# A change to a kernel

A Trainium2 kernel in raw Bass. Each change is traced through the code before it is run; then its result is given, and at the end why.

## The inputs

From the reference program:

~~~python
D_MODEL = 1024
BATCH = 1
SEQ = 256
DEPTH = 1
A_HEADS = 4
A_HEAD_DIM = 128
A_WIDTH = A_HEADS * A_HEAD_DIM
A_CHUNK = 128
B_WIDTH = 512
B_KERNEL = 31
C_HEADS = 8
C_NOPE = 64
C_ROPE = 32
C_QK_DIM = C_NOPE + C_ROPE
C_VDIM = 64
C_Q_RANK = 384
C_KV_RANK = 256
Q_BLOCK = 128
ROPE_THETA = 10000.0
N_BRANCHES = 3
N_EXPERTS = 16
EXPERT_FF = 1536
CAPACITY_FACTOR = 2
EPS = 1e-6
IN_SIZES = (
    A_WIDTH,
    A_WIDTH,
    A_WIDTH,
    A_WIDTH,
    4 * A_HEADS,
    2 * B_WIDTH,
    C_Q_RANK,
    C_KV_RANK,
    C_ROPE,
    N_BRANCHES * D_MODEL,
)
IN_WIDTH = int(sum(IN_SIZES))
IN_OFFSETS = tuple(int(o) for o in np.cumsum(IN_SIZES)[:-1])
DEPTH_2 = 2
N_A = DEPTH_2 // 2
N_B = DEPTH_2 - N_A
CHUNK = 128
D_GATE = D_MODEL
N_GROUPS = 8
GROUP_DIM = D_GATE // N_GROUPS
N_HEADS = 8
HEAD_DIM = 64
V_DIM = 2 * HEAD_DIM
QK_WIDTH = N_HEADS * 2 * HEAD_DIM
V_WIDTH = N_HEADS * V_DIM
D_FF = int(math.ceil(8 * D_MODEL / 3 / 256) * 256)
_drawn_inputs = setup_inputs
def setup_inputs(seed=0):
    out = dict(first_inputs(seed))
    for name, value in second_inputs(seed + 1).items():
        if name != "x":
            out[name + "_2"] = value
    return out
def setup_inputs(seed=0):
    import zlib
    import numpy as np
    out = dict(_drawn_inputs(seed))
    spreads = {}
    factors = {'a_norm_g': 25.452,
     'conv_ln_g': 19.686,
     'conv_ln_b': 19.896,
     'cq_norm_g': 8.0,
     'ckv_norm_g': 8.0,
     'q_norm_g': 8.0,
     'k_norm_g': 5.775,
     'a_v_norm_2': 66.96,
     'b_norm_2': 11.618,
     'b_lambda_2': 6.084,
     'b_subln_2': 95.764,
     'conv_b': 3.9,
     'ffn_norm_g': 8.0,
     'a_b_sp_2': 23.208,
     'ffn_norm_2': 3.753,
     'a_norm_2': 6.074,
     'kv_norm_2': 2.894}
    for name, (base, spread) in spreads.items():
        noise = np.random.default_rng([zlib.crc32(name.encode()), seed]).standard_normal(out[name].shape)
        drawn = base * np.exp(spread * noise) if base else spread * noise
        out[name] = __import__('jax').numpy.asarray(drawn.astype(out[name].dtype))
    for name, factor in factors.items():
        out[name] = (out[name] * factor).astype(out[name].dtype)
    return out
~~~

## The kernel

This version passes the check below. Parts that the changes do not touch are left out, as marked.

~~~python
import math
from contextlib import ExitStack
import concourse.bass as bass
from concourse import mybir
F32 = mybir.dt.float32
F32R = mybir.dt.float32r
ALU = mybir.AluOpType
ACT = mybir.ActivationFunctionType
AX = mybir.AxisListType
P = 128
SEQ = 256
T = SEQ // P
# ... lines 13 to 24 left out
N_EXP, E_FF = 16, 1536
# ... lines 26 to 63 left out
class Stream:
    def __init__(self, ctx, nc, name, ring, hi_bufs, lo_bufs, width=2048):
        self.width = width
        self.ring, self.slots, self.hi_bufs, self.lo_bufs = ring, ring.shape[1], hi_bufs, lo_bufs
        self.hi = self.lo = None
        self.landed = [ctx.enter_context(nc.semaphore(f"{name}_landed{i}")) for i in range(self.slots)]
# ... lines 70 to 72 left out
        self.used = ctx.enter_context(nc.semaphore(f"{name}_used"))
# ... lines 74 to 94 left out
    def load(self, sp, g):
        if g >= self.slots:
            sp.wait_ge(*self.lows[g - self.slots])
        for off, nk, n, src in self.pieces[g]:
            if self.pitch[g] is None:
                dst = self.ring[:, g % self.slots, off:off + nk * n].rearrange("p (k n) -> p k n", n=n)
            else:
                dst = self.ring[:, g % self.slots, 0:nk * self.pitch[g]].rearrange("p (k n) -> p k n", k=nk)[:, :, off:off + n]
            sp.dma_start(dst, src).then_inc(self.landed[g % self.slots], 16)
    def split_hi(self, act, g):
# ... lines 105 to 107 left out
        act.wait_ge(self.landed[g % self.slots], self.arrive[g])
        if g >= self.hi_bufs:
            act.wait_ge(self.used, g - self.hi_bufs + 1)
        act.activation(self.hi[:, g % self.hi_bufs, 0:n], self.ring[:, g % self.slots, 0:n],
                       ACT.Copy).then_inc(self.hi_ready, 1)
    def split_lo(self, eng, g):
# ... lines 114 to 117 left out
        if g >= self.lo_bufs and self.lo_bufs < self.hi_bufs:
            eng.wait_ge(self.used, g - self.lo_bufs + 1)
        eng.tensor_tensor(self.lo[:, g % self.lo_bufs, 0:n], self.ring[:, g % self.slots, 0:n],
# ... lines 121 to 130 left out
def dense_granule(pe, st, g, outs, hi, lo, k0, n, first, last, turned=None, part=None):
# ... lines 132 to 142 left out
    if end == nk:
        mm.then_inc(st.used, 1)
# ... lines 145 to 158 left out
def turn_tokens(pe, m, src, banks, some=range(DC // 2)):
# ... lines 160 to 182 left out
def row(m, name):
    a, n = ROWS[name]
    return m.rows[:, a:a + n]
# ... lines 186 to 188 left out
def mixer(nc, m, I):
    with ExitStack() as ctx:
        def sb(name, shape, dt=F32):
            return ctx.enter_context(nc.sbuf_tensor("sb_" + name, shape, dt))
        def sem(name):
            return ctx.enter_context(nc.semaphore(name))
        ring = m.mid[:, :].rearrange("p (s n) -> p s n", s=6)
        st = Stream(ctx, nc, "mix", ring[:, :, :], 5, 5, GRAN)
# ... lines 197 to 233 left out
        def early(*shape):
# ... lines 235 to 237 left out
            view = m.ring[:, used_up[0]:used_up[0] + n]
# ... lines 239 to 243 left out
        def late_room(*shape):
# ... lines 245 to 247 left out
            view = m.ring2[0:shape[0], used2[0]:used2[0] + n]
# ... lines 249 to 255 left out
        assert used2[0] == SLOT
# ... lines 257 to 305 left out
        x_in, const_in, rows_in, scale_ready = sem("x_in"), sem("const_in"), sem("rows_in"), sem("scale_ready")
        xhi_ready, xlo_ready = sem("xhi_ready"), sem("xlo_ready")
        dve_step, pool_step = sem("mix_dve_step"), sem("mix_pool_step")
        z_act, z_dve = sem("z_act"), sem("z_dve")
        gates_ready, fabs_ready, fexp_ready, logl_ready = (sem(s) for s in ("gates_ready", "fabs_ready", "fexp_ready", "logl_ready"))
        logf_ready, fcum_ps, ir_ready, irow_ps, irow_ready = (
            sem(s) for s in ("logf_ready", "fcum_ps", "ir_ready", "irow_ps", "irow_ready"))
        csum_ready, crstd_ready, cnorm_ready, cturn_ps, chi_ready, clo_ready = (
            sem(s) for s in ("csum_ready", "crstd_ready", "cnorm_ready", "cturn_ps", "chi_ready", "clo_ready"))
        pad_ready, sig_ready, u_ready, uturn_ps, upad_ready, conv_step = (
            sem(s) for s in ("pad_ready", "sig_ready", "u_ready", "uturn_ps", "upad_ready", "conv_step"))
        ctok_ps, bvar_ready, brstd_ready, bn_ready, bturn_ps, silu_ready, ybhi, yblo = (
            sem(s) for s in ("ctok_ps", "bvar_ready", "brstd_ready", "bn_ready", "bturn_ps", "silu_ready", "ybhi", "yblo"))
        qsq_ready, ksq_ready, hss_ready, hrs_ready, qrope_ready, krope_ready, kh_ready = (
            sem(s) for s in ("qsq_ready", "ksq_ready", "hss_ready", "hrs_ready", "qrope_ready", "krope_ready", "kh_ready"))
        qk_ps, qkT_ready, ib_ps, mneg_ready, decay_ready, emt_ready, score_ps, amat_ready, amT_ps, amT_ready, h_ps, hsum_ready, hrstd_ready, hn_ready, hturn_ps, yahi, yalo = (
            sem(s) for s in ("qk_ps", "qkT_ready", "ib_ps", "mneg_ready", "decay_ready", "emt_ready", "score_ps",
                             "amat_ready", "amT_ps", "amT_ready", "h_ps", "hsum_ready", "hrstd_ready", "hn_ready",
                             "hturn_ps", "yahi", "yalo"))
        cqk_ps, cT_ready, cs_ps, cmx_ready, cexp_ready, prT_ps, prT_ready, co_ps, otok_ready, cturned_ps, ychi, yclo = (
            sem(s) for s in ("cqk_ps", "cT_ready", "cs_ps", "cmx_ready", "cexp_ready", "prT_ps",
                             "prT_ready", "co_ps", "otok_ready", "cturned_ps", "ychi", "yclo"))
        merged_ready, mturn_ps, xnT_act, xnT_dve, x0_squared, x1_ready = (
            sem(s) for s in ("merged_ready", "mturn_ps", "xnT_act", "xnT_dve", "x0_squared", "x1_ready"))
        m.mixer_sems = range(st.landed[0].num, x1_ready.num + 1)
        slots = [(name, i) for name in order for i in range(len(blocks[name]))]
        slots.sort(key=lambda s: blocks[s[0]][s[1]][0])
        at_slot = {s: g for g, s in enumerate(slots)}
# ... lines 334 to 354 left out
        for w in range(C_HEADS // 2):
            for s, off in enumerate(spacing):
                put("v", 3, f"c{s + 1}", w, 6 * w + off)
            put("v", 3, "c2b", w, 6 * w + 1, second=True)
        for h in range(A_HEADS):
            for s, off in enumerate(spacing):
# ... lines 361 to 380 left out
        for g, (name, i) in enumerate(slots):
# ... lines 382 to 399 left out
        parity = {name: i % 2 for i, name in enumerate(order)}
# ... lines 401 to 430 left out
        def _(sp):
            sp.dma_start(m.x[:, :, :], I["x"][0].rearrange("(t p) d -> p t d", p=P)).then_inc(x_in, 16)
            for g in range(n_gran):
                st.load(sp, g)
                if g == LOOK - 1:
                    first = P + 8
                    sp.dma_start(m.consts[:, first:], I["c_consts"][:, first:]).then_inc(rows_in, 16)
                    sp.dma_start(m.rows[:, :], I["v_rows"]).then_inc(rows_in, 16)
                    sp.dma_start(sel[:, :, :], I["c_sel"]).then_inc(rows_in, 16)
                    sp.dma_start(m.wr[:, :, :], I["w_router"][0].rearrange("(k p) n -> p k n", p=P)).then_inc(m.wr_in, 16)
                if g in EARLY_AT:
                    if g == EARLY_AT[0]:
                        sp.wait_ge(yalo, A_HEADS)
                        sp.wait_ge(yclo, C_HEADS // 2)
                        sp.wait_ge(conv_step, 4 * B_TAPS)
                        sp.wait_ge(qrope_ready, 1)
                        sp.dma_start(m.rows[:, 0:CAP], I["c_late"][:, 3 * P:]).then_inc(m.late_in, 16)
                    load_expert(sp, m, I, 0, EARLY_AT.index(g))
            for i in range(RING, RING + 2):
                if i == RING:
                    sp.wait_ge(yblo, 4)
                elif i == RING + 1:
                    sp.wait_ge(merged_ready, 2)
                load_expert(sp, m, I, 0, i)
            load_down(sp, m, I, 0, 0)
            sp.wait_ge(*st.lows[max(g for g in range(n_gran) if g % st.slots < st.slots // 2)])
# ... lines 457 to 462 stand in the diff
        @block.scalar
        def _(act):
            first = P + 8
            act.dma_start(m.consts[:, 0:first], I["c_consts"][:, 0:first]).then_inc(const_in, 16)
            act.dma_start(m.cols[:, :], I["v_cols"]).then_inc(const_in, 16)
            act.wait_ge(pad_ready, 1)
            act.activation(csm[:, 0, 0, 0:1], upad[:, 0, 0:1], ACT.Copy)
            act.wait_ge(const_in, 32)
            norm_hi_act(act, m, 0, NB4, xhi, col(m, "mix"), xhi_ready, 0, range(0, 2))
            st.split_hi(act, 0)
            norm_hi_act(act, m, 0, NB4, xhi, col(m, "mix"), xhi_ready, 0, range(2, 4))
            st.split_hi(act, 1)
            norm_hi_act(act, m, 0, NB4, xhi, col(m, "mix"), xhi_ready, 0, range(4, DC))
            for g in range(2, LOOK):
                st.split_hi(act, g)
            norm_act(act, m, 0)
            act.wait_ge(scale_ready, 1)
            act.wait_ge(m.sumsq_ready, T)
            for what, v in steps:
                if what == "split":
                    st.split_hi(act, v)
                elif what == "evac" and v not in by_dve:
                    b = zbanks(v)
                    n = blocks[v][0][3]
                    act.wait_ge(st.used, last_gran(v) + 1)
# ... lines 488 to 565 left out
                elif what == "m1b":
                    act.wait_ge(mneg_ready, v + 1)
                    for j, (a, n) in enumerate(parts):
# ... lines 569 to 609 left out
                elif what == "b5":
                    act.wait_ge(st.used, last_gran("gt5") + 1)
# ... lines 612 to 634 left out
        def _(pe):
# ... lines 636 to 638 left out
            for what, v in steps:
                if what == "gran":
# ... lines 641 to 659 left out
                    turned_at = {"u0": (xlo_ready, range(1, DC + 1)), "out0": (xlo_ready, range(DC + 1, 2 * DC + 1))}.get(name)
# ... lines 661 to 836 left out
        def _(dve):
# ... lines 838 to 865 left out
            for tab, name in enumerate(("q_g", "k_g")):
                g1, g2 = (row(m, name)[:, C_NOPE + a * 16:C_NOPE + (a + 1) * 16].unsqueeze(1).to_broadcast([P, T, 16]) for a in range(2))
                for i, (trig, g) in enumerate((("cos", g1), ("sin", g2), ("cos", g2), ("sin", g1))):
                    dve.tensor_tensor(turns[:, tab, i, :, :], const(m, trig).rearrange("p (t f) -> p t f", t=T), g, ALU.mult)
            link(dve.tensor_tensor(qk_gain[:, :], col(m, "q_nope"), col(m, "k_nope"), ALU.mult))
            for what, v in steps:
                if what == "split":
                    st.split_lo(dve, v)
                elif what == "evac" and v in ("u0", "u1"):
                    b, j = zbanks(v), int(v[1])
                    dve.wait_ge(st.used, last_gran(v) + 1)
# ... lines 877 to 887 left out
                elif what == "evac" and v in by_dve:
                    b = zbanks(v)
                    dve.wait_ge(st.used, last_gran(v) + 1)
# ... lines 891 to 998 left out
                elif what == "m1":
# ... lines 1000 to 1002 left out
                    for j, (a, n) in enumerate(parts):
# ... lines 1004 to 1012 left out
                elif what == "m2":
                    dve.wait_ge(score_ps, v + 1)
                    dve.wait_ge(emt_ready, v + 1)
                    for j, (a, n) in enumerate(parts):
# ... lines 1017 to 1121 left out
                    pool.tensor_tensor(hst[:, 2, :], hst[:, 1, :], m.half[:, 0:T], ALU.pow).then_inc(hrstd_ready, 1)
                elif what == "b2":
                    pool.wait_ge(bvar_ready, 1)
                    link(pool.tensor_scalar(bvar[:, :], bmv[:, :, 1], EPS, None, ALU.add))
                    pool.tensor_tensor(brstd[:, :], bvar[:, :], m.half[:, 0:T], ALU.pow).then_inc(brstd_ready, 1)
            pool.wait_ge(m.sumsq_ready, 2 * T)
            link(pool.tensor_tensor(m.sumsq[:, :], m.sumsq2[:, 0, :], m.sumsq2[:, 1, :], ALU.add))
            norm_pool(pool, m, 1)
J = P // CAP
FJ = E_FF // J
FB = FJ // P
GK = 2
SLOT = GK * E_FF
RING, RING2, MID = 4, 3, 2
NGU = 8
EARLY = NGU
NS = NGU + 2
PAIRS = (0, 2, 4, 6)
# ... lines 1140 to 1148 stand in the diff
        room = m.ring
    elif u < RING + RING2:
        room, u = m.ring2, u - RING
    elif u < RING + RING2 + MID:
        room, u = m.mid, u - RING - RING2
    else:
        room, u = m.e_ring, u - RING - RING2 - MID
    return room[:, u * SLOT:(u + 1) * SLOT]
def load_expert(sp, m, I, e, i, unit=None):
    w = I["w_e_gate"] if i < 4 else I["w_e_up"]
    r = (i % 4) * SLOT
    src = w[0, e, :, :].rearrange("(p k) n -> p (k n)", p=P)[:, r:r + SLOT]
    sp.dma_start(expert_unit(m, HOME.get(i, i) if unit is None else unit), src).then_inc(m.e_landed[i], 16)
def load_pair(sp, m, I, e, i, spare=False):
    w = I["w_e_gate"] if i < 4 else I["w_e_up"]
    r = (i % 4) * SLOT
    src = w[0, e, :, :].rearrange("(p k) n -> p (k n)", p=P)[:, r:r + 2 * SLOT]
    room, u = (m.spare, 0) if spare else (m.ring, i) if i < RING else (m.ring2, i - RING) if i < NGU - 2 else (m.mid, 0)
    sp.dma_start(room[:, u * SLOT:(u + 2) * SLOT], src).then_inc(m.e_landed[i], 16)
def down_rows(m, o, last=False):
    if o < FB:
        return expert_unit(m, NGU if last else HOME[NGU])[:, o * D:(o + 1) * D]
    return m.e_ring[:, (o - FB) * D:(o - FB + 1) * D]
def turn_hidden(dve, m):
    return dve.transpose(m.hT[:, :, :].rearrange("p b (j c) -> p (b j) c", c=CAP), m.sg[:, :].rearrange("c (p o) -> c o p", o=J * FB))
def load_down(sp, m, I, e, i):
    src = I["w_e_down"][0, e, :, :].rearrange("(p o) n -> p (o n)", p=P)
    if i == 0:
        sp.dma_start(expert_unit(m, HOME[NGU]), src[:, 0:SLOT]).then_inc(m.e_landed[NGU], 16)
    else:
        sp.dma_start(m.e_ring[:, 0:3 * SLOT], src[:, SLOT:]).then_inc(m.e_landed[NGU + 1], 16)
def load_last_rows(sp, m, I, e, i):
    src = I["w_e_down"][0, e, :, :].rearrange("(p o) n -> p (o n)", p=P)
    split = (FB - 1) * J * D
    if i == 0:
        sp.dma_start(expert_unit(m, NGU), src[:, 0:SLOT]).then_inc(m.e_landed[NGU], 16)
        sp.dma_start(m.e_ring[:, 0:split - SLOT], src[:, SLOT:split]).then_inc(m.e_landed[NGU], 16)
    else:
        sp.dma_start(m.e_ring[:, split - SLOT:3 * SLOT], src[:, split:]).then_inc(m.e_landed[NGU + 1], 16)
def experts(nc, m, I, st):
    with ExitStack() as ctx:
        def sb(name, shape, dt=F32):
            return ctx.enter_context(nc.sbuf_tensor("sb_" + name, shape, dt))
        def sem(name):
            return ctx.enter_context(nc.semaphore(name))
# ... lines 1194 to 1196 left out
        LAST = N_EXP - 1
        xn = sb("xn", [P, DC, T, P])
        late = m.rows[:, 0:CAP]
# ... lines 1200 to 1210 left out
        landed = m.e_landed
        smx_ready, exp_ready, aff_ready, affT_ps, rank_ready, rank_ps, hot0_ready, gather_ps, hot_ready, hotg_ready, xn_ready = (
            sem(s) for s in ("smx_ready", "exp_ready", "aff_ready", "affT_ps", "rank_ready", "rank_ps", "hot0_ready", "gather_ps",
                             "hot_ready", "hotg_ready", "xn_ready"))
        dve_step = sem("e_dve_step")
        used, xgs_ready, hotgs_ready, g_ps, gs_ready, sg_ready, h_ready, hT_ready, y0_ps, y_act, y_dve, scattered = (
            sem(s) for s in ("e_used", "xgs_ready", "hotgs_ready", "g_ps", "gs_ready", "sg_ready", "h_ready", "hT_ready",
                             "y0_ps", "y_act", "y_dve", "scattered"))
        gain = col(m, "ffn_pk")
        def by_rows(x):
            return x.rearrange("p (q k) -> p k q", k=DC)
        block = ctx.enter_context(nc.Block())
        @block.sync
        def _(sp):
            def load(e, i):
                sp.wait_ge(used, e * NS + (i + 1 - NS))
                if i < NGU:
                    load_expert(sp, m, I, e, i)
                else:
                    load_down(sp, m, I, e, i - NGU)
            def load_pairs(e, pairs):
                for i in pairs:
# ... lines 1233 to 1244 stand in the diff
            load_pairs(LAST, PAIRS[0:3])
            sp.wait_ge(used, LAST * NS + (NGU + 1 - NS))
            for i in range(NGU - 2, NGU):
                load_expert(sp, m, I, LAST, i, i)
            sp.wait_ge(used, LAST * NS)
            for i in range(2):
                load_last_rows(sp, m, I, LAST, i)
        @block.scalar
        def _(act):
            act.wait_ge(smx_ready, 1)
            for t in range(T):
                ins = act.activation(aff[:, t, :], ps[:, LOGIT, t * N_EXP:(t + 1) * N_EXP], ACT.Exp,
                                     bias=smx[:, 1, t:t + 1], scale=m.rstd[:, t:t + 1], accum_out=ssum[:, 0, t:t + 1])
            ins.then_inc(exp_ready, 1)
            for t in range(T):
                act.activation(xn[:, :, t, :], by_rows(m.x[:, t, :]), ACT.Copy, scale=m.rstd[:, t:t + 1]).then_inc(xn_ready, 1)
            def hidden(e):
                act.wait_ge(used, e * NS + 4)
                act.activation(sg[:, :], ps[:, GATE, 0:FJ], ACT.Silu).then_inc(sg_ready, 1)
# ... lines 1264 to 1268 left out
            hidden(0)
            out(0)
            with act.Fori(1, LAST) as e:
                hidden(e)
                out(e)
            hidden(LAST)
        @block.tensor
        def _(pe):
# ... lines 1277 to 1283 left out
            for t, h in ((1, 1), (0, 0), (0, 1)):
                start_sum(t, h)
            for h in range(WARM):
                pe.matmul(ps[:, GATE, :], m.ident, m.x[:, 0, 0:BANK], start=True, stop=True)
            pe.wait_ge(rank_ready, 1)
            for t in range(T):
                mm = pe.transpose(ps[:, RANK, t * N_EXP:(t + 1) * N_EXP], rank[:, t * P:(t + 1) * P], m.ident[0:N_EXP, 0:N_EXP])
            mm.then_inc(rank_ps, 1)
            def gather(e):
                pe.wait_ge(hot0_ready, e + 1)
                for c in range(DC):
                    for t in range(T):
                        mm = pe.matmul(ps[:, UP, SEQ + c * CAP:SEQ + (c + 1) * CAP], xn[:, c, t, :], hot0[:, t, :],
                                       start=t == 0, stop=t == T - 1)
                mm.then_inc(gather_ps, 1)
            pe.wait_ge(xn_ready, T)
            gather(0)
            def scatter(h):
                for t in range(T):
# ... lines 1303 to 1313 stand in the diff
                        pe.wait_ge(landed[i], e * 16 + 16)
                    for q in range(GK):
                        k = (i % 4) * GK + q
                        for j in range(J):
                            mm = pe.matmul(ps[j * CAP:(j + 1) * CAP, GATE if i < 4 else UP, 0:FJ], xgs[:, k, :],
                                           rows[:, q * E_FF + j * FJ:q * E_FF + (j + 1) * FJ],
                                           start=i in (turn[0], RING) and q == 0, stop=i in (turn[-1], NGU - 1) and q == GK - 1)
                    mm.then_inc(used, 1)
            def out(e):
                pe.wait_ge(h_ready, e + 1)
                gather(e + 1)
                pe.wait_ge(hotgs_ready, e + 1)
                for t in range(T):
                    mm = pe.transpose(ps[:, UP, t * P:(t + 1) * P], hotgs[:, t, :, :].rearrange("p j c -> p (j c)"), m.ident)
                mm.then_inc(g_ps, 1)
                pe.wait_ge(hT_ready, e + 1)
                for i, rows in ((NGU, range(0, FB)), (NGU + 1, range(FB, J * FB))):
                    pe.wait_ge(landed[i], e * 16 + 16)
                    for h in range(2):
                        for o in rows:
                            b, j = o // J, o % J
                            mm = pe.matmul(ps[j * CAP:(j + 1) * CAP, DOWN[h], :], hT[:, b, j * CAP:(j + 1) * CAP],
                                           down_rows(m, o)[:, h * BANK:(h + 1) * BANK], start=b == 0, stop=b == FB - 1)
                        if i == NS - 1 and h == 0:
                            mm.then_inc(y0_ps, 1)
                    mm.then_inc(used, 1)
                pe.wait_ge(gs_ready, e + 1)
                pe.wait_ge(y_act, e + 1)
                scatter(0)
                pe.wait_ge(y_dve, e + 1)
# ... lines 1344 to 1350 stand in the diff
                out(e)
            hidden(LAST, pairs=PAIRS[0:3])
        @block.vector
        def _(dve):
            n_step = [0]
            def link(ins):
                n_step[0] += 1
                ins.then_inc(dve_step, 1)
                dve.wait_ge(dve_step, n_step[0])
            dve.wait_ge(m.rstd_ready, 2)
            link(dve.tensor_reduce(smx[:, 0, :], ps[:, LOGIT, 0:T * N_EXP].rearrange("p (t e) -> p t e", t=T), AX.X, ALU.max))
            dve.scalar_tensor_tensor(smx[:, 1, :], smx[:, 0, :], -1.0, m.rstd[:, :], ALU.mult, ALU.mult).then_inc(smx_ready, 1)
            dve.wait_ge(exp_ready, 1)
            link(dve.reciprocal(ssum[:, 1, :], ssum[:, 0, :]))
            for t in range(T):
                dve.tensor_scalar(aff[:, t, :], aff[:, t, :], ssum[:, 1, t:t + 1], None, ALU.mult).then_inc(aff_ready, 1)
            dve.wait_ge(affT_ps, 1)
            src = ps[0:N_EXP, AFF, 0:SEQ]
# ... lines 1369 to 1395 left out
            def hidden(e):
                dve.wait_ge(sg_ready, e + 1)
                dve.wait_ge(used, e * NS + NGU)
                dve.tensor_tensor(hs[:, :], ps[:, UP, 0:FJ], sg[:, :], ALU.mult).then_inc(h_ready, 1)
            def out(e):
# ... lines 1401 to 1404 left out
                dve.wait_ge(used, e * NS + NS)
                dve.tensor_copy(ysb[:, BANK:], ps[:, DOWN[1], :]).then_inc(y_dve, 1)
            hidden(0)
            out(0)
            with dve.Fori(1, LAST) as e:
                hidden(e)
                out(e)
            hidden(LAST)
        @block.gpsimd
        def _(pool):
# ... lines 1415 to 1424 left out
            with pool.Fori(0, N_EXP - 1) as e:
# ... lines 1426 to 1429 left out
def second_stream(m, ctx, nc, I):
    st = Stream(ctx, nc, "net", m.ring[:, :].rearrange("p (s n) -> p s n", n=2048), 3, 3)
# ... lines 1432 to 1462 left out
def add_to_x(dve, m, st, at, name, banks, h, done=None):
    dve.wait_ge(st.used, at[name][-1] + 1)
# ... lines 1465 to 1469 left out
def gmlp(nc, m, I, st, at, use):
    with ExitStack() as ctx:
        def sb(name, shape, dt=F32):
            return ctx.enter_context(nc.sbuf_tensor("sb_" + name, shape, dt))
        def sem(name):
            return ctx.enter_context(nc.semaphore(name))
        ps = m.ps
        def room(u, n=0):
            return expert_unit(m, u)[:, n:n + 2 * D]
        ut, vt = (room(u).rearrange("p (t d) -> p t d", t=T) for u in (NGU + 1, NGU + 2))
        wsp = room(NGU - 1)[:, 0:D].rearrange("p (q s) -> p q s", q=G_GROUPS)
        gain = room(NGU - 1)[:, D:]
        bst, bmv, bvar, brs = sb("g_bst", [P, T, 2, 6]), sb("g_bmv", [P, T, 2]), sb("g_bvar", [P, T]), sb("g_brs", [P, T])
        tmp = room(NGU + 3).rearrange("p (q t d) -> p q t d", q=G_GROUPS, t=T)
        wsp_in, gain_in, wsp_ready = sem("wsp_in"), sem("gain_in"), sem("wsp_ready")
        z_act, var_ready, rs_ready, v_ready, sp_ps, mix_ready, mixT_ps, mhi, mlo, out_read = (
            sem(s) for s in ("g_z_act", "g_var_ready", "g_rs_ready", "g_v_ready", "sp_ps", "g_mix_ready", "g_mixT_ps",
                             "g_mhi", "g_mlo", "g_out_read"))
        dve_step, tmp_ready = sem("g_dve_step"), sem("g_tmp_ready")
        xhi_ready, xlo_ready = sem("g_xhi_ready"), sem("g_xlo_ready")
        hT_ready, g_ps, gs_ready, y_ps, y_act, y_dve, sum_ps, x_act, x_dve = (
            sem(s) for s in ("g_hT_ready", "g_g_ps", "g_gs_ready", "g_y_ps", "g_y_act", "g_y_dve", "g_sum_ps",
                             "g_x_act", "g_x_dve"))
        GATE, UP, DOWN = 4, 5, (6, 7)
        LAST = N_EXP - 1
# ... lines 1495 to 1503 left out
        def _(sp):
            for g in range(st.slots):
                st.load(sp, g)
            sp.dma_start(wsp[:, :, :], I["w_spT"]).then_inc(wsp_in, 16)
            sp.dma_start(gain[:, :], I["a_v_norm_2"][0].partition_broadcast(P)).then_inc(gain_in, 16)
            for g in range(first + st.slots, last + 1 + st.slots):
                st.load(sp, g)
        @block.scalar
        def _(act):
# ... lines 1513 to 1535 left out
            for i, name in enumerate(order):
# ... lines 1537 to 1543 left out
                act.wait_ge(st.used, at[name][-1] + 1)
# ... lines 1545 to 1547 left out
            for i, g in enumerate(at["go0"] + at["go1"]):
# ... lines 1549 to 1566 left out
        def _(pe):
# ... lines 1568 to 1571 left out
            for i, (rows, idle) in enumerate((((0, 1), 6), ((2,), 1))):
                for _ in range(idle):
                    pe.matmul(ps[:, GATE, :], m.ident, m.x[:, 0, 0:BANK], start=True, stop=True)
                pe.wait_ge(m.e_landed[NGU + i], LAST * 16 + (32, 16)[i])
                for h in range(2):
                    for b in rows:
# ... lines 1578 to 1605 left out
            def turn(half):
# ... lines 1607 to 1614 left out
            for i, name in enumerate(order):
# ... lines 1616 to 1619 left out
                for j, g in enumerate(at[name]):
# ... lines 1621 to 1624 left out
                    for part in ((0, 2), (2, 4)):
                        if name == "u1" and j == 1 and part[0]:
                            turn(0)
                        dense_granule(pe, st, g, [ps[:, b, :] for b in zb(i)], m.xhi, m.xlo, 4 * j, BANK, j == 0, j == 1,
                                      None, part)
            for h in range(2):
                for j, g in enumerate(at[f"go{h}"]):
# ... lines 1632 to 1634 left out
                    for part in ((0, 3), (3, 4)):
                        if h == 0 and j == 0 and part[0]:
                            turn(1)
# ... lines 1638 to 1698 left out
def swiglu(nc, m, I, st, at, l, use, base, finish, out=None):
    with ExitStack() as ctx:
        def sb(name, shape, dt=F32):
            return ctx.enter_context(nc.sbuf_tensor(f"sb_f{l}_" + name, shape, dt))
        def sem(name):
            return ctx.enter_context(nc.semaphore(f"f{l}_" + name))
# ... lines 1705 to 1708 left out
        xhi_ready, xlo_ready, silu_ready, ft_ready, turn_ps, ahi_ready, alo_ready, sums_ready, x_ready = (
            sem(s) for s in ("xhi_ready", "xlo_ready", "silu_ready", "ft_ready", "turn_ps", "ahi_ready", "alo_ready",
                             "sums_ready", "x_ready"))
        final = out is not None
        if final:
            gain_row, gain_in = sb("gain_row", [P, D]), sem("gain_in")
            y, halves, ends = sb("y", [P, T, D]), sb("halves", [P, T, 2]), sb("ends", [P, T, 2])
            half_sum, scaled, first_done, mean_done, end_ready, y_act, y_dve = (
                sem(s) for s in ("half_sum", "scaled", "first_done", "mean_done", "end_ready", "y_act", "y_dve"))
# ... lines 1718 to 1732 left out
        def w_hi(act, i, it):
            g = g0 + i
            n = st.size(g)
            act.wait_ge(st.landed[g % st.slots], shift(it, 16 * len(st.pieces[g])) + st.arrive[g])
            act.wait_ge(st.used, shift(it, ROUND) + (g - st.hi_bufs + 1))
            act.activation(st.hi[:, g % st.hi_bufs, 0:n], st.ring[:, g % st.slots, 0:n], ACT.Copy).then_inc(st.hi_ready, 1)
# ... lines 1739 to 1742 left out
        def w_lo(eng, i, it):
# ... lines 1744 to 1746 left out
            eng.tensor_tensor(st.lo[:, g % st.hi_bufs, 0:n], st.ring[:, g % st.slots, 0:n],
# ... lines 1748 to 1757 left out
        def _(sp):
            def load(i, it):
                g = g0 + i
                lo_done(sp, i - st.slots, it)
                for off, nk, n, src in pieces(i, it):
                    dst = st.ring[:, g % st.slots, off:off + nk * n].rearrange("p (k n) -> p k n", n=n)
                    sp.dma_start(dst, src).then_inc(st.landed[g % st.slots], 16)
            def pieces(i, it):
# ... lines 1766 to 1770 left out
                rows = I["ffn_w_gu_2"][l, k * P:(k + 4) * P, :]
                return [(a * 4 * FW, 4, FW, rows[:, bass.ds(it * (BLOCKS * FW) + (a * D_FF + b * FW), FW)]
                         .rearrange("(k p) n -> p k n", p=P)) for a in range(2)]
            for i in range(st.slots, 3 + ROUND):
                st.load(sp, g0 + i)
            with sp.Fori(0, TURNS - 1) as it:
                for r in range(ROUND):
                    load(3 + ROUND + r, it)
            for i in range(3 + ROUND * TURNS, n_gran):
                st.load(sp, g0 + i)
            for g in range(g0 + n_gran, min(g0 + n_gran + st.slots, len(st.pieces))):
                st.load(sp, g)
# ... lines 1783 to 1789 left out
        def _(act):
# ... lines 1791 to 1796 left out
            def part(b, it):
                i = gu_index(b)
                for r in range(0 if b else 1, 3 if b else 2):
# ... lines 1800 to 1803 left out
                    if r == 1:
                        act.wait_ge(st.used, shift(it, ROUND) + (g0 + i + 2))
# ... lines 1806 to 1813 left out
            with act.Fori(0, TURNS) as it:
# ... lines 1815 to 1831 left out
        def _(pool):
            norm_pool(pool, m, use)
            with pool.Fori(0, TURNS) as it:
# ... lines 1835 to 1850 left out
        def _(pe):
            def gate_up(b, it, js=(0, 1)):
                for j in js:
# ... lines 1854 to 1866 left out
                    mm.then_inc(st.used, 1)
# ... lines 1868 to 1870 left out
            def one_sum(b, t, h):
# ... lines 1872 to 1876 left out
                for k in range(FC):
                    at_, al_ = hi[:, k, t * P:(t + 1) * P], lo[:, k, t * P:(t + 1) * P]
                    for n, (a, w) in enumerate(((at_, whi), (at_, wlo), (al_, whi))):
                        mm = pe.matmul(out, a, w[:, k, hs], start=b == 0 and k == 0 and n == 0, stop=True, skip_group_check=True)
                return mm
            def down(b, it):
                weights_ready(b, it)
                for t in range(T):
                    if b == FN - 2 and t == 1:
                        turn(FN - 1, 0)
# ... lines 1887 to 1890 left out
                mm.then_inc(st.used, 1)
            def last_downs():
# ... lines 1893 to 1895 left out
                turn(FN - 1, 0)
# ... lines 1897 to 1900 left out
                one_sum(FN - 2, 1, 1).then_inc(st.used, 1)
# ... lines 1902 to 1904 left out
                one_sum(FN - 1, 1, 1).then_inc(st.used, 1)
            def turn(b, it):
# ... lines 1907 to 1913 left out
            turn(0, 0)
            gate_up(1, 0, (1,))
            down(0, 0)
            turn(1, 0)
            with pe.Fori(0, TURNS) as it:
                for b in range(2, 2 + BLOCKS):
                    gate_up(b, it)
                    down(b - 1, it)
                    turn(b, it)
# ... lines 1923 to 1929 left out
        def _(dve):
# ... lines 1931 to 1955 left out
            with dve.Fori(0, TURNS) as it:
# ... lines 1957 to 1966 left out
            for t in range(T) if final else ():
                for h in range(2):
                    if 2 * t + h < 3:
                        dve.wait_ge(sums_ready, 2 * t + h + 1)
                    else:
                        dve.wait_ge(st.used, g0 + n_gran)
# ... lines 1973 to 1988 left out
def diff_attention(nc, m, I, st, at, use, base, finish):
    with ExitStack() as ctx:
        def sb(name, shape, dt=F32):
            return ctx.enter_context(nc.sbuf_tensor("sb_" + name, shape, dt))
        def sem(name):
            return ctx.enter_context(nc.semaphore(name))
# ... lines 1995 to 1998 left out
        def mid(*shape):
            n = math.prod(shape)
            view = m.mid[:, used_up[0]:used_up[0] + n]
# ... lines 2002 to 2004 left out
        qt, kt, vt = mid(T, D), mid(T, D), sb("d_v", [P, T, D])
        dist, lam_in_ = sb("dist", [P, 3 * P]), mid(N_LAM)
        lam, lamw = sb("lam", [P, 8]), mid(2 * D_DIM)
        sub = sb("sub", [P, 1])
        qkT, bias = mid(2, SEQ), mid(2, 3 * P)
# ... lines 2010 to 2013 left out
        ost, on = sb("d_ost", [P, 3, T]), mid(T, D_V)
        xhi_ready, xlo_ready, z_act, dist_in, lam_in, dve_step, pool_step = (
            sem(s) for s in ("d_xhi_ready", "d_xlo_ready", "d_z_act", "d_dist_in", "d_lam_in", "d_dve_step", "d_pool_step"))
        lsum_ready, lexp_ready, lam_ready = sem("lsum_ready"), sem("lexp_ready"), sem("lam_ready")
        bias_ready, qk_ps, qkT_ready, s_ps, mx_ready, e_ready, a_ready, aT_ps, aT_ready, o_ps, osum_ready, ors_ready, on_ready, oT_ps, ohi, olo = (
            sem(s) for s in ("bias_ready", "d_qk_ps", "d_qkT_ready", "s_ps", "d_mx_ready", "e_ready", "a_ready", "aT_ps",
# ... lines 2020 to 2041 left out
        def _(sp):
            sp.dma_start(dist[:, :], I["c_late"][:, 0:3 * P]).then_inc(dist_in, 16)
            sp.dma_start(lam_in_[:, :], I["v_lam"]).then_inc(lam_in, 16)
            for g in range(first + st.slots, last + 1 + st.slots):
                st.load(sp, g)
        @block.scalar
        def _(act):
            def evac(name):
                act.wait_ge(st.used, at[name][-1] + 1)
# ... lines 2051 to 2127 left out
        def _(pe):
            def granule(name, j, part=None):
# ... lines 2130 to 2135 left out
                hi, lo = {"q": (m.xhi, m.xlo), "o": (yhi, ylo)}.get(name[0], (khi, klo))
                turned = {"q0": (m.lo_ready, [base + n for n in (1, 2, 3, 4, 5, 6, 9, 10)]),
                          "k0": (m.lo_ready, [base + n for n in (13, 14, 15, 16, 7, 8, 11, 12)])}.get(name)
# ... lines 2139 to 2241 left out
                    link(dve.scalar_tensor_tensor(ratio[:, :], sm[:, s % 2, 0:2], lam[:, 5:6], sm[:, s % 2, 6:8], ALU.mult, ALU.mult))
                    for t in range(T):
                        ins = dve.scalar_tensor_tensor(e[:, 0, spans[t]], e[:, 1, spans[t]], ratio[:, t:t + 1], e[:, 0, spans[t]],
                                                       ALU.mult, ALU.add)
                    ins.then_inc(a_ready, 1)
                if s >= 1:
                    dve.wait_ge(ohi, s)
                    dve.scalar_tensor_tensor(ylo[:, s - 1, :], ps[:, AO, SEQ:], sub[:, 0:1], yhi[:, s - 1, :].bitcast(F32),
                                             ALU.mult, ALU.subtract).then_inc(olo, 1)
                for g in splits[s] if s >= 1 else splits[0][1:]:
                    st.split_lo(dve, first + g)
            add_to_x(dve, m, st, at, "o0", zb("o0"), 0, m.x_half)
            norm_lo_dve(dve, m, use + 1, [0, 1, 2, 3], m.xhi, m.xlo, col(m, "ffn1"), m.hi_ready, m.lo_ready, base + 2 * DC, range(4))
def program(nc, I, out):
    m = Shared()
    with ExitStack() as ctx:
        def sb(name, shape, dt=F32):
            return ctx.enter_context(nc.sbuf_tensor("sb_" + name, shape, dt))
# ... lines 2260 to 2265 stand in the diff
        m.ident, m.half = const(m, "ident"), const(m, "half")
        m.sumsq_ready, m.meansq_ready, m.rstd_ready = sem("sumsq_ready"), sem("meansq_ready"), sem("rstd_ready")
        m.wr, m.wr_in, m.logits_ps = sb("wr", [P, DC, N_EXP]), sem("wr_in"), sem("logits_ps")
        m.sumsq2, m.warm = sb("sumsq2", [P, 2, T]), sb("warm", [P, 1])
        m.xturn_ps, m.out_done = sem("xturn_ps"), sem("out_done")
        m.x_half, m.hi_ready, m.lo_ready = sem("x_half"), sem("hi_ready"), sem("lo_ready")
        m.ring = sb("ring", [P, RING * SLOT])
        m.late_in = sem("late_in")
        m.e_landed = [sem(f"e_landed{i}") for i in range(NS)]
        m.mid = sb("mid", [P, MID * SLOT])
        st, at = second_stream(m, ctx, nc, I)
        with ExitStack() as late:
            def room(name, *shape):
                return late.enter_context(nc.sbuf_tensor("sb_" + name, [P, *shape], F32, side="right"))
            with ExitStack() as first:
                m.ring2 = first.enter_context(nc.sbuf_tensor("sb_ring2", [P, RING2 * SLOT], F32))
                with ExitStack() as under:
                    def below(name, shape, side):
                        return under.enter_context(nc.sbuf_tensor("mix_" + name, [P, *shape], F32R, side=side))
                    m.mix_whi, m.mix_yahi = below("whi", [5, GRAN], "left"), below("yahi", [4, SEQ], "left")
                    m.mix_wlo = below("wlo", [5, GRAN], "right")
                    m.mix_xhi, m.mix_xlo = below("xhi", [DC, SEQ], "right"), below("xlo", [DC, SEQ], "right")
                m.spare = first.enter_context(nc.sbuf_tensor("sb_spare", [P, SPARES * SLOT], F32))
                m.e_ring = room("e_ring", (SPARE - RING - RING2 - MID) * SLOT)
                mixer(nc, m, I)
                m.hotgs, m.sg, m.hT = room("hotgs", T, P // CAP, CAP), room("sg", FJ), room("hT", FB, P)
                a = CONSTS["anti"][0]
                m.gs, m.ysb = m.consts[:, a:a + SEQ], m.xs[:, 1, :]
                experts(nc, m, I, st)
            m.xhi, m.xlo = sb("xhi2", [P, DC, SEQ], F32R), sb("xlo2", [P, DC, SEQ], F32R)
# ... lines 2296 to 2299 left out
        def after_ffn(dve):
            dve.wait_ge(st.used, at["ffn0"] + 3 * FN)
# ... lines 2302 to 2309 left out
_INS = ["x", "w_in", "w_a_out", "w_b_out", "w_uq", "w_ukv", "w_c_out", "w_out", "w_router", "w_e_gate", "w_e_up",
        "w_e_down", "a_w_in_2", "a_v_norm_2", "a_w_out_2", "ffn_w_gu_2", "ffn_w_down_2", "kv_w_2",
        "b_w_q_2", "b_w_o_2", "final_norm_2"]
def constants():
# ... lines 2314 to 2319 left out
    turn = lambda y: y.reshape(T, P, 16).transpose(1, 0, 2).reshape(P, T * 16)
    c = {
# ... lines 2322 to 2324 left out
        "cos": turn(np.cos(ang)), "sin": turn(np.sin(ang)),
# ... lines 2326 to 2332 left out
def arrays_of(inputs):
    import numpy as np
    f = {k: np.asarray(v) for k, v in inputs.items()}
    one = np.ones(P, np.float32)
    vec = {"mix": f["mix_norm_g"], "a_norm": f["a_norm_g"], "conv_w": f["conv_w"], "conv_b": f["conv_b"],
           "ln_g": f["conv_ln_g"], "ln_b": f["conv_ln_b"], "cq": f["cq_norm_g"], "ckv": f["ckv_norm_g"],
           "ffn": f["ffn_norm_g"], "ffn_pk": f["ffn_norm_g"].reshape(P, DC).T, "gmlp": f["a_norm_2"], "ffn0": f["ffn_norm_2"][0], "ffn1": f["ffn_norm_2"][1],
           "kv": f["kv_norm_2"], "bq": f["b_norm_2"], "b_sp": f["a_b_sp_2"], "subln": f["b_subln_2"]}
    for name in ("q", "k"):
        vec[f"{name}_nope"] = np.concatenate([one[:C_ROPE], f[f"{name}_norm_g"].reshape(-1)[:C_NOPE], one[C_QK:]])
    rows = {"b_if": f["b_if"], "q_g": f["q_norm_g"], "k_g": f["k_norm_g"]}
    arrays = {n: np.ascontiguousarray(f[n]) for n in _INS}
    arrays["w_spT"] = np.ascontiguousarray(f["a_w_sp_2"][0].transpose(2, 0, 1))
    arrays["v_cols"] = np.ascontiguousarray(np.concatenate([vec[n].reshape(-1, P).T for n in COLS], 1))
    line = np.concatenate([rows[n].reshape(-1) for n in ROWS])
    arrays["v_rows"] = np.ascontiguousarray(np.broadcast_to(line, (P, N_ROWS)))
    arrays["v_lam"] = np.ascontiguousarray(np.broadcast_to(f["b_lambda_2"].reshape(-1), (P, N_LAM)))
    arrays["c_consts"], arrays["c_sel"], arrays["c_late"] = constants()
    return arrays
def kernel(**inputs):
# ... lines 2353 to 2359 stand in the diff
    program(nc, I, out)
    return run_bass_kernel_spmd(nc, [arrays], core_ids=[0]).results[0]["out"]
~~~

## The check

Each version is built for the chip and then run in the instruction-level simulator with its race detector on. The run must end, and the outputs must be finite and agree with the reference within bounds. A version can fail by a data race, a semaphore race, a deadlock, NaN or inf, wrong values, a read of memory that it has not written, or a refusal by the build. The simulator fills memory that was never written with NaN and refuses most reads of bytes that still belong to an earlier tile. The race detector takes semaphore waits and drains, with what follows from them, as order. Queue order serves between TensorE's matmuls and transposes, except in the row-tile case below; on another engine it does not order a compute instruction's write after an earlier compute instruction's read, whatever the distance. It also counts as data races, when nothing orders them, two engines on one PSUM bank and 32-partition quadrant, reads included; two matmuls from different row tiles of one tiling mode into one bank and quadrant; and two Pool instructions in which different Q7 cores both read or both write the same 16 partitions, the cores being counted from each operand's start partition. A wait on an engine's compute instruction covers its earlier compute instructions. Most reads of SBUF or PSUM bytes last written under another tensor's name are refused, padding included.

## Change 1, to the kernel above

~~~diff
--- before.py
+++ after.py
@@ -457,6 +457,7 @@
             load_expert(sp, m, I, 0, RING + 2)
             sp.wait_ge(*st.lows[max(g for g in range(n_gran) if g % st.slots >= st.slots // 2)])
             load_expert(sp, m, I, 0, RING + 3)
+            load_expert(sp, m, I, 1, 2, EXTRA)
             sp.wait_ge(st.used, n_gran)
             load_down(sp, m, I, 0, 1)
             load_pair(sp, m, I, 1, 0, True)
@@ -1140,9 +1141,14 @@
 TURN0 = (2, 3, 0, 1)
 HOME = {NGU - 2: NGU - 1, NGU - 1: NGU, NGU: NGU - 2}
 SPARE, SPARES = NGU + P // CAP, 2
+EXTRA = SPARE + SPARES
+ROOMS1 = {0: SPARE, 1: SPARE + 1, 2: EXTRA, 3: 2, 4: 3, 5: 4, 6: 5, 7: 7}
+FREED1 = {3: 1, 4: 2, 5: 5, 6: 6, 7: 7}
 LOGIT, AFF, RANK = 0, 6, 7
 WARM = 3
 def expert_unit(m, u):
+    if u == EXTRA:
+        return m.extra[:, :]
     if u >= SPARE:
         return m.spare[:, (u - SPARE) * SLOT:(u - SPARE + 1) * SLOT]
     if u < RING:
@@ -1233,12 +1239,18 @@
                     sp.wait_ge(used, e * NS + (i + 2 - NS))
                     load_pair(sp, m, I, e, i)
             sp.sem_clear(m.mixer_sems)
-            for n, i in enumerate(TURN0[0:2]):
-                sp.wait_ge(used, n + 1)
-                load_expert(sp, m, I, 1, i)
-            for i in range(RING, NS):
+            for i in range(3, NGU):
+                sp.wait_ge(used, FREED1[i])
+                load_expert(sp, m, I, 1, i, ROOMS1[i])
+            for i in range(NGU, NS):
                 load(1, i)
-            with sp.Fori(2, LAST) as e:
+            for i in PAIRS:
+                last_in_rooms = {0: 1, 2: 4, 4: 6, 6: 7}[i]
+                sp.wait_ge(used, NS + last_in_rooms + 1)
+                load_pair(sp, m, I, 2, i)
+            for i in range(NGU, NS):
+                load(2, i)
+            with sp.Fori(3, LAST) as e:
                 load_pairs(e, PAIRS)
                 for i in range(NGU, NS):
                     load(e, i)
@@ -1303,11 +1315,11 @@
                     mm = pe.matmul(ps[:, ACC[2 * t + h], :], gs[:, t * P:(t + 1) * P], ysb[:, h * BANK:(h + 1) * BANK],
                                    start=False, stop=True, skip_group_check=True)
                 mm.then_inc(scattered, 1)
-            def hidden(e, pairs=(), spare=(), turn=range(RING)):
+            def hidden(e, pairs=(), rooms={}, turn=range(RING)):
                 pe.wait_ge(xgs_ready, e + 1)
                 for i in (*turn, *range(RING, NGU)):
                     alone = len(pairs) == 3 and i >= NGU - 2
-                    rows = expert_unit(m, SPARE + i if i in spare else i if alone else HOME.get(i, i))
+                    rows = expert_unit(m, rooms.get(i, i if alone else HOME.get(i, i)))
                     if alone and i == NGU - 1:
                         pe.wait_ge(landed[i], 3 * 16)
                     elif i - 1 not in pairs:
@@ -1344,7 +1356,7 @@
                 scatter(1)
             hidden(0, turn=TURN0)
             out(0)
-            hidden(1, (0,), (0, 1))
+            hidden(1, (0,), ROOMS1)
             out(1)
             with pe.Fori(2, LAST) as e:
                 hidden(e, pairs=PAIRS)
@@ -2260,6 +2272,7 @@
         def sem(name):
             return ctx.enter_context(nc.semaphore(name))
         m.ps = ctx.enter_context(nc.psum_tensor("ps", [P, 8, BANK], F32))
+        m.extra = sb("extra", [P, SLOT])
         m.x, m.xs = sb("x", [P, T, D]), sb("xs", [P, T, D])
         m.sumsq, m.meansq, m.rstd = sb("sumsq", [P, T]), sb("meansq", [P, T]), sb("rstd", [P, T])
         m.consts, m.cols, m.rows = sb("consts", [P, N_CONSTS]), sb("cols", [P, N_COLS]), sb("rows", [P, N_ROWS])
@@ -2353,7 +2366,7 @@
     import numpy as np
     import concourse.bacc as bacc
     from concourse.bass_utils import run_bass_kernel_spmd
-    nc = bacc.Bacc("TRN2", target_bir_lowering=False, num_devices=1)
+    nc = bacc.Bacc("TRN2", target_bir_lowering=False, num_devices=1, dynamic_dma_scratch_size=1024)
     arrays = arrays_of(inputs)
     I = {n: nc.dram_tensor(n, a.shape, mybir.dt.from_np(a.dtype), kind="ExternalInput").ap() for n, a in arrays.items()}
     out = nc.dram_tensor("out", (1, SEQ, D), F32, kind="ExternalOutput").ap()
~~~

### Trace

1. The diff, hunk by hunk.
- Mixer `sp`: adds `load_expert(sp, m, I, 1, 2, EXTRA)`, a DMA into `m.extra` on `e_landed[2]`.
- Constants: `EXTRA` = 12 + 2 = 14 (FB = 3 from `b == FB - 1` over `rows` (0, 1), (2,), so FJ = 384, J = 4, CAP = 32, SPARE = 12); `ROOMS1`, `FREED1`.
- `expert_unit`: unit 14 is `m.extra`.
- Experts `sp`: expert 1's pieces 3..7 go to units 2, 3, 4, 5, 7 behind `FREED1`; expert 2 is unrolled with its own `used` waits; `Fori` starts at 3.
- `pe` `hidden`: `rooms` replaces `spare`; `hidden(1, (0,), ROOMS1)`.
- `program`: `sb("extra", [P, SLOT])`, 3072 × 4 = 12288 bytes per partition.
- `kernel`: `dynamic_dma_scratch_size=1024`.

2. Space. The new tensor takes 12288 bytes. The Trainium skill, SBUF — State Buffer, states that 16 KiB per partition is reserved as scratch for the software descriptor rings; 16384 − 1024 = 15360 bytes come free, 3072 more than `extra` needs. Every printed `dma_start` is on `sp` or `act`, which do not use that ring. The allocation sits at the outer level, so the later left-side tensors shift together, and `spare` keeps its place over `whi` and `yahi`. The full total cannot be formed: many shapes are left out.

3. Units and counts of `used`. Units 0..3 are `ring`, 4..6 `ring2`, 7..8 `mid`. `HOME` = {6: 7, 7: 8, 8: 6}. Expert 0 with `TURN0` increments `used` in order: piece 2 → 1, 3 → 2, 0 → 3, 1 → 4, 4 → 5, 5 → 6, 6 (unit 7) → 7, 7 (unit 8) → 8, down → 9, 10. The Trainium skill, TensorE: Matmul & The Clock Gate, states that matmuls start and end in program order, so each count covers all earlier reads.

4. Expert 1's loads against expert 0's reads. Piece 3 → unit 2 at `used` ≥ 1 (piece 2 read). Piece 4 → unit 3 at ≥ 2 (piece 3 read). Piece 5 → unit 4 at ≥ 5 (piece 4 read). Piece 6 → unit 5 at ≥ 6 (piece 5 read). Piece 7 → unit 7 at ≥ 7 (piece 6 read there). Unit 6, which holds the down rows, is untouched until `load(1, 8)` at `10 + 9 - 10` = 9. Each overwrite waits for exactly its reader. On the read side `rooms.get(i, ...)` gives the same units, `alone` is false with one pair, and piece 1 in unit 13 comes with `load_pair(sp, m, I, 1, 0, True)`, covered by the `landed[0]` wait at 32.

5. Expert 2's pair loads against expert 1's reads. Expert 1 runs in order 0..7, `used` = 11 + i after piece i. Pair 0 writes units 0, 1 at ≥ 12; their last readers were expert 0's pieces at 3, 4. Pair 2 writes units 2, 3 at ≥ 15; expert 1's pieces 3, 4 finish at 14, 15. Pair 4 writes `ring2` 0, 1 (units 4, 5) at ≥ 17; pieces 5, 6 finish at 16, 17. Pair 6 writes `mid` (units 7, 8) at ≥ 18; piece 7 finishes at 18. Down loads wait for 19 and 20. In `Fori`, e = 3 waits for 22, 24, 26, 28 as before, and expert 2 reads the `HOME` units. No overwrite precedes its read, and no wait asks for a count that depends on a later load.

6. The new DMA itself. `m.extra` has no earlier reader, and PE reads it under the same name after a `landed[2]` wait. The source slice `r = 2 * SLOT` of `w_e_gate[0, 1]` is in bounds. The memory side of this access closes; the semaphore side remains.

7. Who increments `e_landed[2]`, and when? The mixer issues expert 0's piece 2 through `load_expert(sp, m, I, 0, EARLY_AT.index(g))`, since the later loops start at `RING`; that is +16 on `e_landed[2]`. The new line adds another +16 on the same semaphore in the same `sp` stream. PE's first wait on it is in `hidden(0, turn=TURN0)`: `pe.wait_ge(landed[i], e * 16 + 16)`, that is `landed[2]` ≥ 16. The removed lines `sp.wait_ge(used, n + 1)` then `load_expert(sp, m, I, 1, i)` issued the second increment only after `used` ≥ 1, which follows that wait and the matmuls of piece 2. That wait leaves with the block.

8. Does anything order the first DMA's completion before the second one's issue? Between them `sp` waits on `yblo`, `merged_ready` and `st.lows[...]`. These are mixer compute counts, and no printed mixer line waits on `m.e_landed[2]`. The Trainium skill, DMA: Bandwidth & Descriptors, states that each DMA engine posts its own +1, that completion is not first-in first-out per issuing engine, and that with two DMAs in flight on one semaphore a wait can pass on the later one's increments. So both increments stand unordered in the mixer.

9. Does the block boundary close it? What the end of `nc.Block()` waits for is not printed, and the Trainium skill does not say. A barrier of the engines does not order the landing of these `sp` DMAs; the experts block still waits on `landed`. Test against `e_landed[0]`, where the passing code also puts two DMAs in the mixer: expert 0's piece 0 and `load_pair(sp, m, I, 1, 0, True)`. How PE waits for piece 0 of expert 0 passes through the printed line, giving 16, unless a left-out branch treats it; `TURN0` puts pieces 0, 1 after 2, 3. This leaves a doubt: either the checker accepts the pattern because both transfers span 128 partitions on one queue, or an order exists in left-out lines. The hunk's context shows `elif i - 1 not in pairs:` directly before line 1314, and a special wait of 32 is not shown. With the same 16 rings per DMA and a strongly ordered increment per engine, a count of 16 can still mix engines, so the doubt does not close on hardware facts alone. One difference is printed: before the pair load stands `sp.wait_ge(st.used, n_gran)`, while the new load is issued ahead of it; that wait names stream matmuls, not `e_landed`.

10. Remaining counts. `landed[2]`: expert 1 waits 32, expert 2 waits 48, with one +16 each. Odd pieces 3, 5, 7 reach 32 after expert 1; the last expert's piece 7 waits `3 * 16`, which matches 16 + 16 + 16. `landed[1]` stays at 16. PSUM flags are unchanged: `start` at `turn[0]` and `RING`.

11. Weighing. Units, overwrite waits, counts and space close in steps 2 to 6 and 10. The open item is step 7: two unordered-looking increments on `e_landed[2]` before a wait at 16. The passing `e_landed[0]` case has the same shape with the same intervening waits, and both DMAs of each semaphore fall in the mixer block with the wait in the next block, so whatever orders one pair most plausibly orders the other. The riskiest new access on memory is piece 7 into unit 7, closed by `sp.wait_ge(used, FREED1[i])` with 7. A semaphore race on `e_landed[2]` ranks first among faults, a refusal over the scratch size second. The forecast is a pass, with moderate confidence.

Verdict before the run: it passes the check (chance of passing: 66 in 100).

### Result

The version failed with a semaphore race.

~~~text
SemaphoreRace: PE (I-3310) waits for semaphore $115 e_landed4 >= 16, which can be met by SP (I-237) (incremented it to 16) and also by SP (I-3126) (incremented it to 32): on hardware the wait may pass after either.
~~~

## Trying a fix

The message says that PE's wait for `e_landed4` ≥ 16 can be met by I-237, which raised it to 16, or by I-3126, which raised it to 32: expert 0's piece 4, loaded in the mixer, and expert 1's. `FREED1[4]` = 2 frees unit 3 once piece 3 is read. In `TURN0` order PE then still has pieces 0 and 1 before its wait on piece 4; the old `load(1, 4)` waited for 5. Pieces 3, 5, 6 and 7 (1, 5, 6, 7) are likewise issued before PE's wait on the same piece, and piece 2 has no count at all. Each second increment must follow the first one. A wait by `sp` on that semaphore supplies this and keeps the early rooms; raising `FREED1` would delay them.

~~~diff
--- before.py
+++ after.py
@@ -458,4 +458,5 @@
             sp.wait_ge(*st.lows[max(g for g in range(n_gran) if g % st.slots >= st.slots // 2)])
             load_expert(sp, m, I, 0, RING + 3)
+            sp.wait_ge(m.e_landed[2], 16)
             load_expert(sp, m, I, 1, 2, EXTRA)
             sp.wait_ge(st.used, n_gran)
@@ -1242,4 +1243,5 @@
             for i in range(3, NGU):
                 sp.wait_ge(used, FREED1[i])
+                sp.wait_ge(landed[i], 16)
                 load_expert(sp, m, I, 1, i, ROOMS1[i])
             for i in range(NGU, NS):
~~~

Before each new load `sp` has seen the full 16 of expert 0's DMA, so the second increment is ordered after the one that PE's wait counts. The awaited DMAs stand earlier in the same `sp` stream, so no deadlock should arise. Units, totals and later counts stay as they are; expert 2's loads follow PE's waits at 32. The remaining risk is a fault hidden behind the first one, in left-out lines. A pass is likely. Chance of passing: 86 in 100.

The patched version passed the check.

The pass confirms that the two `sp` waits cure the fault; the patched version was not run on a chip. "must follow the first one" is too strong: an increment ordered after PE's wait is safe too. The counts for pieces 3, 5, 6 and 7 allow the load to be issued before PE's wait; they do not force it. The waits for pieces 2 and 3, likely spare, were not tested alone. Given up is flight overlap: `sp` stalls, later loads included, until expert 0's same piece has landed.

## Why change 1 failed

The rule: with DMAs that each add 16 to one semaphore, an increment that a wait does not count has to be ordered after that wait, or after the increments it counted. It comes from how counting waits are checked; the hardware fact that step 8 cites agrees, since a later DMA's engines can fill the count while the earlier one is partly landed. Before the change, each of these loads waited on `used` until PE had read expert 0's same piece.

The trace in hindsight. Step 4's "Each overwrite waits for exactly its reader." is true of the buffers, but it does not ask whether `FREED1` also orders the semaphore. Step 11 went wrong in taking it as enough: "Units, overwrite waits, counts and space close in steps 2 to 6 and 10" left only step 7's item open. The unit is `ROOMS1[i]` while the semaphore stays `m.e_landed[i]`, the first printed in the call and the second in `load_expert`. Step 7 asked "Who increments `e_landed[2]`, and when?" for one semaphore only; step 10 compared totals, not order.

Step 11's "whatever orders one pair most plausibly orders the other" closed on the passing code. Its "same intervening waits" is false: as step 9 noted, `sp.wait_ge(st.used, n_gran)` stands before the pair load but after the new load. Step 8's "both increments stand unordered" is likely false for the checker: pieces 0..3 of expert 0 are issued inside the `st.load` loop, and waits on granules loaded later in the same `sp` stream likely cover them. Piece 4 is issued after that loop and lacks this cover, which likely explains why its semaphore is named rather than `e_landed2` or `e_landed3`. `EARLY_AT` is not printed, and the patched version, with waits on all of pieces 2 to 7, does not tell.

To carry over. When a prefetch DMA is moved earlier into another buffer but keeps its completion semaphore, check for every index that its issue follows the consumer's previous wait on that semaphore, or the landing which that wait counts, not only the last read of the destination.
